# Encoder trunk: RWKV mixer, windowed attention, feed-forward and convolution blocks

A Trainium2 kernel in Tile, and a series of changes to it. Each change is traced through the code, then its result is given.

The kernel runs two encoder layers over a 1024 by 1024 input in two halves of `T` = 512 positions. Dense products run on TensorE with operands that `split` and `weight_part` divide into high and low parts, and Vector and Scalar move the PSUM results to SBUF. `rwkv` works on units of 256 positions and one head pair; the generators `prep`, `stacks`, `invert`, `chain` and `finish` yield so that the work of several units can be interleaved. In that phase PSUM is shared by tags: "d", "w" and "a" have two banks each, "v" and "c" one. The scheduler derives semaphores from tile accesses, keeps the accesses to one bank in code order and grants a slot at a tile's first write; manual edges only group the dense matmuls into runs.

## The inputs

The reference program's inputs, by name, type and shape:

~~~text
x: float32 [1, 1024, 1024]
l0_norm_mix: float32 [1024]
l0_w_in: float32 [1024, 3328]
l0_shift_mu: float32 [1792]
l0_w0: float32 [512]
l0_w2: float32 [64, 512]
l0_a0: float32 [512]
l0_a2: float32 [64, 512]
l0_g2: float32 [128, 512]
l0_k_k: float32 [512]
l0_k_a: float32 [512]
l0_r_k: float32 [512]
l0_lnx_w: float32 [512]
l0_lnx_b: float32 [512]
l0_rel_bias: float32 [8, 257]
l0_w_out: float32 [1024, 1024]
l0_norm_ffn: float32 [1024]
l0_ffn_up: float32 [1024, 4096]
l0_ffn_down: float32 [4096, 1024]
l1_norm_mix: float32 [1024]
l1_pw1: float32 [1024, 2048]
l1_pw1_b: float32 [2048]
l1_dw: float32 [31, 1024]
l1_dw_b: float32 [1024]
l1_ln_w: float32 [1024]
l1_ln_b: float32 [1024]
l1_pw2: float32 [1024, 1024]
l1_pw2_b: float32 [1024]
l1_norm_ffn: float32 [1024]
l1_ffn_up: float32 [1024, 4096]
l1_ffn_down: float32 [4096, 1024]
final_norm: float32 [1024]
~~~

## The kernel

This version passes the check below. Parts that the changes do not touch are left out, as marked.

~~~python
import math
from contextlib import ExitStack, contextmanager, nullcontext
import concourse.bass as bass
import concourse.tile as tile
from concourse import mybir
from concourse._compat import with_exitstack
F32 = mybir.dt.float32
F32R = mybir.dt.float32r
AF = mybir.ActivationFunctionType
ALU = mybir.AluOpType
AX = mybir.AxisListType
P = 128
D = 1024
SEQ = 1024
T = 512
KT = 8
KH = 4
C = 64
RT = 256
NCH = RT // C
RW = 512
DFF = 4096
TAPS = 31
EXTW = 767
KEYS = 640
RING = 768
RWKV_TILES = 14
Q0, K0, V0 = 14, 18, 22
VECS = [
# ... lines 30 to 33 left out
VOFF = {}
# ... lines 35 to 38 left out
NVEC = _o
CONSTS = [("ident", 128), ("bones", 128), ("mask", 128), ("xinit", 128), ("scan1", NCH * (C + 1))]
COFF = {}
# ... lines 42 to 45 left out
NCONST = _o
LINE = 32
RUN = 6, 12, 6
def whole(n):
    return -(-n // LINE) * LINE
@with_exitstack
def encoder_trunk(ctx: ExitStack, tc: tile.TileContext, x, vecs, consts, ext, w2a2, g2, w_in, w_out,
                  up0, dn0, pw1, pw2, up1, dn1, out):
    nc = tc.nc
    PS = bass.MemoryType.PSUM
    cpool = ctx.enter_context(tc.tile_pool(name="cpool", bufs=1))
    xpool = ctx.enter_context(tc.tile_pool(name="xpool", bufs=8))
    spool = ctx.enter_context(tc.tile_pool(name="spool", bufs=8))
    wpool = ctx.enter_context(tc.tile_pool(name="wpool", bufs=2))
    dpool = ctx.enter_context(tc.tile_pool(name="dpool", bufs=2))
    tiny = ctx.enter_context(tc.tile_pool(name="tiny", bufs=1))
    dram = ctx.enter_context(tc.tile_pool(name="dram", bufs=1, space=bass.MemoryType.DRAM))
# ... lines 63 to 67 left out
    def psum(tag):
        return ps[tag].tile([P, T], F32, tag=tag, name=tag)
    @contextmanager
    def banks(**counts):
        with ExitStack() as st:
            for tag, n in counts.items():
                ps[tag] = st.enter_context(tc.tile_pool(name="ps_" + tag, bufs=n, space=PS, reuse_waits="tile"))
            yield
    cst = cpool.tile([P, whole(NCONST)], F32, tag="cst", name="cst")
    nc.scalar.dma_start(cst[:, 0:P], consts[:, 0:P])
    nc.scalar.dma_start(cst[:, P:NCONST], consts[:, P:])
    vec = cpool.tile([P, whole(VOFF["dw"])], F32, tag="vec", name="vec")
    nc.scalar.dma_start(vec[:, 0 : VOFF["dw"]], vecs[:, 0 : VOFF["dw"]])
    def con(name, lo=0, n=None):
        n = dict(CONSTS)[name] if n is None else n
        return cst[:, COFF[name] + lo : COFF[name] + lo + n]
    def v(name, j):
        return vec[:, VOFF[name] + j : VOFF[name] + j + 1]
    ident, bones = con("ident"), con("bones")
    ones = cpool.tile([P, P], F32, tag="ones", name="ones")
    nc.gpsimd.memset(ones[:], 1.0)
    small = cpool.tile([P, LINE], F32, tag="small", name="small")
# ... lines 90 to 96 left out
    OMM = VOFF["dw"]
# ... lines 98 to 102 left out
    offd = cpool.tile([P, 4, 16], F32, tag="offd", name="offd")
# ... lines 104 to 107 left out
    cent = cpool.tile([P, C], F32, tag="cent", name="cent")
    nc.vector.tensor_tensor(out=cent[:], in0=ident[:, 0:C], in1=ident[:, C:P], op=ALU.add)
    nc.vector.tensor_scalar(cent[:], cent[:], -1.0 / C, None, op0=ALU.add)
    sfin = cpool.tile([P, 4, C], F32, tag="sfin", name="sfin")
    nc.gpsimd.memset(sfin[:], 0.0)
    pd = [dram.tile([P, SEQ], F32, tag=f"pd{i}", name=f"pd{i}") for i in range(Q0)]
    vd = dram.tile([SEQ, RW], F32, tag="vd", name="vd")
    ph = {i: dram.tile([P, SEQ], F32, tag=f"ph{i}", name=f"ph{i}") for i in range(Q0, V0)}
    pl = {i: dram.tile([P, SEQ], F32, tag=f"pl{i}", name=f"pl{i}") for i in range(Q0, V0)}
    yd = [dram.tile([P, SEQ], F32, tag=f"yd{i}", name=f"yd{i}") for i in range(KT)]
    xd = [[dram.tile([P, T], F32, tag=f"xd{h}_{i}", name=f"xd{h}_{i}") for i in range(KT)] for h in range(2)]
    level = {"run": 10, "support": 1_000_000, "mixer": 2_000_000, "attn": 3_000_000, "dense": 4_000_000}
    class At:
        def __init__(self, name):
            self.name = name
        def __enter__(self):
            self.save = tc.cur_priority
            tc.cur_priority = level[self.name]
        def __exit__(self, *a):
            level[self.name] = tc.cur_priority
            tc.cur_priority = self.save
    runs = {"n": 0, "size": 1, "head": None}
    def dense(*a, **k):
        lead = runs["n"] % runs["size"] == 0
        with At("dense" if lead else "run"):
            ins = nc.tensor.matmul(*a, **k)
        if lead:
            runs["head"] = ins
        else:
            tc.add_manual_dep(ins.ins, runs["head"].ins.name,
                              mybir.DependencyInfo(mybir.DependencyClass.NoSync, mybir.DependencyReason.DATA),
                              reason="dense steps in runs")
        runs["n"] += 1
    def run_of(n):
        runs.update(n=0, size=n)
    def boost():
        return At("support")
    def tmp(tag="t1"):
        return dpool.tile([P, T], F32, tag=tag, name=tag)
    def split(src, k, scale=None):
        pool = extra[0] if extra[0] is not None and k < 2 else spool
        hi = pool.tile([P, T], F32R, tag="xh", name="xh")
        lo = pool.tile([P, T], F32R, tag="xl", name="xl")
        if scale is None:
            nc.scalar.copy(hi[:], src)
            nc.vector.tensor_tensor(out=lo[:], in0=src, in1=hi[:].bitcast(F32), op=ALU.subtract)
        else:
            nc.scalar.activation(hi[:], src, AF.Copy, scale=scale)
            nc.vector.scalar_tensor_tensor(out=lo[:], in0=src, scalar=scale, in1=hi[:].bitcast(F32),
                                           op0=ALU.mult, op1=ALU.subtract)
        return hi, lo
    ALL = slice(0, T)
    class Stat:
        def __init__(self, pool=None, pre="", ps=None):
            self.acc, self.pool, self.pre, self.ps, self.r = None, pool or dpool, pre, ps or "d", None
        def add(self, src, cols=ALL):
            if self.acc is None:
                self.acc = self.pool.tile([P, T], F32, tag=self.pre + "acc", name="acc", bufs=1)
                nc.scalar.activation(self.acc[:], src, AF.Square)
            else:
                sq = self.pool.tile([P, T], F32, tag=self.pre + "t2", name="t2")
                nc.scalar.activation(sq[:, cols], src[:, cols], AF.Square)
                nc.vector.tensor_tensor(out=self.acc[:, cols], in0=self.acc[:, cols], in1=sq[:, cols], op=ALU.add)
        def sums(self, eps_col=0):
            q = psum("o" if wide[0] and self.ps == "d" else self.ps)
            with At("dense") if wide[0] else nullcontext():
                for j in range(4):
                    nc.tensor.matmul(q[:, j : j + 1], self.acc[:, j * P : (j + 1) * P], ones[:, 0:1], start=True, stop=True)
            c = tiny.tile([P, 4], F32, tag="rc", name="rc", bufs=4)
            nc.vector.tensor_scalar(c[:], q[:, 0:4], 1.0 / D, kc[:, eps_col : eps_col + 1], op0=ALU.mult, op1=ALU.add)
            nc.vector.reciprocal(out=c[:], in_=c[:])
            nc.scalar.activation(c[:], c[:], AF.Sqrt)
            self.part = q, c
        def spread(self):
            q, c = self.part
            with At("dense") if wide[0] else nullcontext():
                for j in range(4):
                    nc.tensor.transpose(q[:, j * P : (j + 1) * P], c[:, j : j + 1].to_broadcast([P, P]), ident)
            self.r = self.pool.tile([P, T], F32, tag=self.pre + "rstd", name="rstd", bufs=1)
            nc.scalar.copy(self.r[:], q[:])
        def rstd(self, eps_col=0):
            if self.r is None:
                self.sums(eps_col)
                self.spread()
            return self.r
    def weight_part(src, n):
        raw = wpool.tile([P, KH, P], F32, tag="wr", name="wr", bufs=4)
        nc.sync.dma_start(raw[:].rearrange("p a b -> p (a b)").rearrange("p (k n) -> p k n", n=n),
                          src.rearrange("(k p) n -> p k n", p=P))
        hi = wb[0].tile([P, KH, P], F32R, tag="wh", name="wh")
        lo = wb[0].tile([P, KH, P], F32R, tag="wl", name="wl")
        nc.scalar.copy(hi[:], raw[:])
        nc.vector.tensor_tensor(out=lo[:], in0=raw[:], in1=hi[:].bitcast(F32), op=ALU.subtract)
        return hi, lo
    def weights(w, row0, m):
        return [weight_part(w[row0 + k0 * P : row0 + (k0 + KH) * P, P * m : P * m + P], P) for k0 in range(0, KT, KH)]
    SPARE = ["d", "d", "a", "a"]
    def gemm(w, row0, mts, rhs, evac, st=None, first=(), taper=False, after=None, halves=False):
        mts = list(mts)
        step = 2 if wide[0] else 1
# ... lines 208 to 215 left out
        def tail():
            with boost():
                for m, c in late_m:
                    after(m, c)
            late_m.clear()
        def flush():
            with boost():
                for m, c, q in held:
                    evac(m, q, c)
            held.clear()
        def get(m):
            if m not in loaded:
                loaded[m] = weights(w, row0, m)
            return loaded[m]
        for i, (grp, cols) in enumerate(units):
# ... lines 231 to 253 left out
            else:
                flush()
            if after is not None:
                late_m += [(m, cols) for m in grp]
        if late_m:
            deferred.append(tail)
    IN_ORDER = [12, 13] + [t for j in range(4) for t in (j, 4 + j, 8 + j)] + list(range(14, 22))
    def load_x(h, xrp, out=None):
        raws = [xrp.tile([P, KT * P], F32, tag="xr", name="xr", bufs=4) for _ in range(4)]
        def fetch(lo, hi):
            for t in range(4):
                nc.sync.dma_start(raws[t][:, lo:hi], x[h * T + t * P : h * T + (t + 1) * P, lo:hi])
# ... lines 266 to 272 left out
        else:
            fetch(0, D)
        xs, rhs = [], []
        st = Stat(pool=out, ps="c")
        for k in range(KT):
            q = psum("w" if k % 2 else "a") if h == 0 else psum("w")
            for t in range(4):
                nc.tensor.transpose(q[:, t * P : (t + 1) * P], raws[t][:, k * P : (k + 1) * P], ident)
            if h == 0:
                rhs.append(split(q[:], k, v("g0", k)))
                xt = xpool.tile([P, T], F32, tag="x", name="x")
                if k % 2:
                    nc.vector.tensor_copy(xt[:], q[:])
                else:
                    nc.scalar.copy(xt[:], q[:])
                xs.append(xt)
            else:
                xt = xrp.tile([P, T], F32, tag="xo", name="xo", bufs=2)
                nc.scalar.copy(xt[:], q[:])
                nc.sync.dma_start(xd[1][k][:], xt[:])
                st.add(xt[:])
        for xt in xs:
            st.add(xt[:])
        return xs, rhs, st, first
    def reload_x(h, lp):
        rhs = []
        with boost():
            for k in range(KT):
                xt = lp.tile([P, T], F32, tag="xo", name="xo", bufs=4)
                nc.sync.dma_start(xt[:], xd[h][k][:])
                rhs.append(split(xt[:], k, v("g0", k)))
        return rhs
    def w_in_gemm(h, rhs, st, first=()):
# ... lines 306 to 326 left out
        for k in range(KT):
# ... lines 328 to 331 left out
            for t, q in enumerate(qs):
                ts = slice(t * P, (t + 1) * P)
                dense(q[:], xh[:, ts], hi, start=(k == 0), stop=False)
                dense(q[:], xl[:, ts], hi, start=False, stop=False)
# ... lines 336 to 341 left out
    def rwkv(h, rp, nbuf):
        keep = {}
        for n, w in (("xdt", C), ("wx", C + 1)):
            t = rp.tile([P, whole(NCH * w)], F32, tag=n, name=n)
            t = keep[n] = t[:, 0 : NCH * w].rearrange("p (c t) -> p c t", t=w)
            nc.gpsimd.memset(t, 0.0)
        for i in range(2):
            t = keep["xt", i] = rp.tile([P, NCH, 2, C], F32, tag=f"xt{i}", name=f"xt{i}")
            nc.gpsimd.memset(t[:], 0.0)
        units = []
        for tb in range(2 * h, 2 * h + 2):
            units += rwkv_block(tb, rp, nbuf, keep)
        n = len(units)
        for i in range(n + 2):
# ... lines 356 to 368 left out
    def rwkv_block(tb, rp, nbuf, keep):
        t0 = tb * RT
        lora_in = {}
        def e(tag="e", bufs=6):
            return rp.tile([P, RT], F32, tag=tag, name=tag, bufs=bufs)
        def load_p(ct):
            t = rp.tile([P, whole(RT + 1)], F32, tag="pt", name="pt", bufs=2)
            if tb == 0:
                nc.gpsimd.memset(t[:, 0:1], 0.0)
                nc.sync.dma_start(t[:, 1 : RT + 1], pd[ct][:, 0:RT])
            else:
                nc.sync.dma_start(t[:, 0 : RT + 1], pd[ct][:, t0 - 1 : t0 + RT])
            return t
        def mix(ct, dst):
            t = load_p(ct)
            d = e()
            nc.scalar.activation(d[:], t[:, 1 : RT + 1], AF.Copy, scale=vec[:, OMM + ct : OMM + ct + 1])
            nc.vector.scalar_tensor_tensor(out=dst, in0=t[:, 0:RT], scalar=v("mu", ct), in1=d[:],
                                           op0=ALU.mult, op1=ALU.add)
        def bank():
            return psum("w")
        def rbank():
            return bank()[:, 0:RT]
        def vbank():
            return psum("v")[:, 0:RT]
        def cbank():
            return psum("c")
        def head_sums(q, src):
            for b in range(RT // P):
                nc.tensor.matmul(q[:, 2 * b : 2 * b + 2], src[:, b * P : (b + 1) * P], bones[:, 0 : C + 1 : C],
                                 start=True, stop=True)
            return tiny.tile([P, 4], F32, tag="hs", name="hs", bufs=3)
        def head_spread(q, r, wide):
            nc.scalar.copy(wide[:].rearrange("p (h c) -> p h c", c=C), r[:].unsqueeze(2).to_broadcast([P, 4, C]))
            for b in range(RT // P):
                nc.tensor.transpose(q[:, b * P : (b + 1) * P], wide[:, b * P : (b + 1) * P], ident)
        def shared():
# ... lines 406 to 408 left out
            sg = rp.tile([P, RT], F32, tag="sg", name="sg", bufs=2)
# ... lines 410 to 413 left out
            for i, s in enumerate((slice(0, C), slice(C, P))):
                o = slice(C - C * i, P - C * i)
                st = lora_in[i] = rp.tile([P, RT], F32R, tag=f"xl{i}", name=f"xl{i}", bufs=1)
                nc.scalar.copy(st[s, :], xwa[s, :])
                nc.vector.tensor_tensor(out=st[o, :], in0=xwa[s, :], in1=st[s, :].bitcast(F32), op=ALU.subtract)
        def prep(hp, u):
# ... lines 420 to 427 left out
            vp = rp.tile([P, RT], F32, tag="vp", name="vp", bufs=nbuf - 1)
# ... lines 429 to 441 left out
            dx = rp.tile([P, whole(NCH * (C + 1))], F32, tag="dx", name="dx", bufs=1)
# ... lines 443 to 447 left out
            dc = tiny.tile([P, NCH], F32, tag="dc", name="dc", bufs=3)
# ... lines 449 to 463 left out
            ar = rp.tile([P, NCH, 2 * C], F32, tag="ar", name="ar", bufs=nbuf)
            nc.vector.scalar_tensor_tensor(out=ar[:, :, 0:C], in0=d3(kkn[:]), scalar=-1.0, in1=dx[:, :, 0:C],
                                           op0=ALU.mult, op1=ALU.mult)
            nc.vector.tensor_tensor(out=ar[:, :, C : 2 * C], in0=d3(r[:]), in1=dx[:, :, 1 : C + 1], op=ALU.mult)
            aa = e()
            nc.vector.scalar_tensor_tensor(out=aa[:], in0=ta[:], scalar=1.0, in1=dinv[:], op0=ALU.add, op1=ALU.mult)
            bk = rp.tile([P, NCH, 2 * C], F32, tag="bk", name="bk", bufs=nbuf - 1)
            for lo, off in ((0, 0), (64, C)):
                s = slice(lo, lo + 64)
                nc.vector.scalar_tensor_tensor(out=bk[s, :, off : off + C], in0=d3(aa[s, :]), scalar=0.5,
                                               in1=d3(kkn[s, :]), op0=ALU.mult, op1=ALU.mult)
            nc.scalar.activation(ta[:], ta[:], AF.Identity, bias=half[:, 12 + hp : 13 + hp],
# ... lines 476 to 478 left out
            for lo, off in ((0, C), (64, 0)):
                s = slice(lo, lo + 64)
                nc.vector.tensor_tensor(out=bk[s, :, off : off + C], in0=d3(kp[s, :]), in1=d3(dinv[s, :]), op=ALU.mult)
            yield
            bon = e()
            nc.vector.scalar_tensor_tensor(out=bon[:], in0=r[:], scalar=v("r_k", hp), in1=kp[:],
                                           op0=ALU.mult, op1=ALU.mult)
            bps = rbank()
            nc.tensor.matmul(bps, bones, bon[:], start=True, stop=True)
            bv = rp.tile([P, RT], F32, tag="bv", name="bv", bufs=nbuf)
            nc.vector.tensor_tensor(out=bv[:], in0=bps, in1=vp[:], op=ALU.mult)
            yield
            g = rp.tile([P, NCH, 2, 2, C], F32, tag="g", name="g", bufs=nbuf)
            mask = con("mask").rearrange("p (k t) -> p k t", k=2).unsqueeze(1).to_broadcast([P, 4, 2, C])
            for q4 in range(NCH // 4):
                mb = [bank(), bank()]
                for j in range(4):
                    c = 4 * q4 + j
                    for hd in range(2):
                        s = slice(64 * hd, 64 * hd + 64)
                        nc.tensor.matmul(mb[hd][:, j * P : (j + 1) * P], bk[s, c, :], ar[s, c, :],
                                         start=True, stop=True)
                for hd in range(2):
                    nc.vector.tensor_tensor(out=g[:, 4 * q4 : 4 * q4 + 4, :, hd, :],
                                            in0=mb[hd][:].rearrange("p (j k t) -> p j k t", k=2, t=C),
                                            in1=mask, op=ALU.mult)
            msc = dram.tile([2, 16, 16, 16], F32, tag=f"msc{tb}{hp}", name="msc")
# ... lines 506 to 510 left out
            nb = rp.tile([P, 16 * 16], F32, tag="nb", name="nb", bufs=nbuf - 1)
            m0 = msc[:]
            for hd in range(2):
                nc.sync.dma_start(nb[C * hd : C * hd + C, :],
                                  bass.AP(tensor=m0.tensor, offset=m0.offset + 4096 * hd,
                                          ap=[[0, 4], [256, 16], [1, 256]]))
            u.update(hp=hp, g=g, ar=ar, bk=bk, vp=vp, dc=dc, bv=bv, nb=nb)
        def invert(u):
            hp, g, nb = u["hp"], u["g"], u["nb"]
            xi = rp.tile([P, 4, 16], F32, tag="xi", name="xi", bufs=1)
# ... lines 521 to 523 left out
            fold = rp.tile([P, 8, 16], F32, tag="pr", name="fold", bufs=1)
# ... lines 525 to 529 left out
            for r in range(8):
                n = 2 * r + 2
                pr = rp.tile([P, 2, 4, 16], F32, tag="pr", name="pr", bufs=1)
                nc.vector.tensor_tensor(out=pr[:, :, :, 0:n],
                                        in0=pairs[:, r, :, 0:n].unsqueeze(2).to_broadcast([P, 2, 4, n]),
                                        in1=xi[:, :, 0:n].unsqueeze(1).to_broadcast([P, 2, 4, n]), op=ALU.mult)
                nc.vector.tensor_reduce(out=xi[:, :, n - 2 : n].rearrange("p j r -> p r j"), in_=pr[:, :, :, 0:n],
                                        op=ALU.add, axis=AX.X)
                if r == 4:
                    yield
            xsc = dram.tile([2, 16, 16, 16], F32, tag=f"xsc{tb}{hp}", name="xsc")
            x0 = xsc[:]
            for hd in range(2):
                nc.sync.dma_start(bass.AP(tensor=x0.tensor, offset=x0.offset + 4096 * hd,
                                          ap=[[64, 4], [256, 16], [1, 64]]),
                                  xi[C * hd : C * hd + C, :, :].rearrange("p a b -> p (a b)"))
            xd16 = keep["xdt"]
            for hd in range(2):
                for b in range(4):
                    p0 = 64 * hd + 16 * b
                    nc.sync.dma_start(xd16[p0 : p0 + 16, :, 16 * b : 16 * b + 16],
                                      xsc[hd, 4 * b : 4 * b + 4, :, :].rearrange("i j r -> j i r"))
            xn = e("e2", 2)
            nc.vector.transpose(out=xn[:], in_=xd16.rearrange("p c t -> p (c t)"))
            blk = lambda a: a.rearrange("p (c t) -> p c t", t=C)
            hs = [slice(0, C), slice(C, P)]
            tq = vbank()
            for c in range(NCH):
                for hd, s in enumerate(hs):
                    nc.tensor.matmul(tq[s, c * C : c * C + C], g[s, c, 0, hd, :], xn[s, c * C : c * C + C],
                                     start=True, stop=True)
            yield
            at = rp.tile([P, RT], F32, tag="at", name="at", bufs=1)
            nc.vector.tensor_tensor(out=blk(at[:]), in0=blk(tq),
                                    in1=offd[:].rearrange("p a b -> p (a b)").unsqueeze(1).to_broadcast([P, NCH, C]),
                                    op=ALU.mult)
            rhs = xd16
            for i in range(3):
                uq = vbank()
                for c in range(NCH):
                    for s in hs:
                        nc.tensor.matmul(uq[s, c * C : c * C + C], at[s, c * C : c * C + C], rhs[s, c, :],
                                         start=True, stop=True)
                yield
                if i < 2:
                    rhs = blk(e("e2", 2)[:])
                    nc.vector.tensor_tensor(out=rhs, in0=blk(uq), in1=xd16, op=ALU.add)
            xt = u["xt"] = keep["xt", hp % 2]
            for hd, s in enumerate(hs):
                nc.vector.tensor_tensor(out=xt[s, :, hd, :], in0=blk(uq)[s, :, :], in1=xd16[s, :, :], op=ALU.add)
        def stacks(u):
            bk, vp = u["bk"], u["vp"]
            bkt = rp.tile([P, NCH, 2, C], F32, tag="bkt", name="bkt", bufs=nbuf - 1)
            vs = rp.tile([P, 2, 2, NCH, C], F32, tag="vs", name="vs", bufs=nbuf - 1)
            u.update(bkt=bkt, vs=vs)
            tp = psum("v")
            for c in range(NCH):
                nc.tensor.transpose(tp[:, c * P : (c + 1) * P], bk[:, c, :], ident)
            nc.scalar.copy(bkt[:].rearrange("p c h t -> p (c h t)"), tp[:])
            yield
            tp = vbank()
            halves = ((0, slice(0, C), slice(C, P)), (1, slice(C, P), slice(0, C)))
            for c in range(NCH):
                for hd, s, o in halves:
                    nc.tensor.matmul(tp[o, c * C : c * C + C], vp[s, c * C : c * C + C], cent[s, :], start=True, stop=True)
            for hd, s, o in halves:
                nc.scalar.copy(vs[o, :, hd, :, :].rearrange("p k c t -> p k (c t)"),
                               tp[o, :].unsqueeze(1).to_broadcast([C, 2, RT]))
            yield
        def late(u):
            g, ar, hp = u["g"], u["ar"], u["hp"]
            for hd in range(2):
                s = slice(64 * hd, 64 * hd + 64)
                nc.scalar.copy(g[s, :, 0, hd, :], ar[s, :, 0:C])
        def chain(u):
            hp, g, ar, dc, bkt, vs, xt = (u[n] for n in ("hp", "g", "ar", "dc", "bkt", "vs", "xt"))
            uv, sv = vs[:, 0, :, :, :], vs[:, 1, :, :, :]
            hs = [slice(0, 64), slice(64, 128)]
            for hd in range(2):
                nc.vector.tensor_copy(sv[hs[hd], hd, 0, :], sfin[hs[hd], hp, :])
            cb = cbank()
            zp, up, sp = cb[:, 0:P], cb[:, 0:C], cb[:, P : 2 * P]
            own = [slice(0, C), slice(C, P)]
            for c in range(NCH):
                nc.tensor.matmul(zp, g[:, c, 0, :, :].rearrange("p h t -> p (h t)"), sv[:, :, c, :], start=True, stop=True)
                zs = rp.tile([P, C], F32, tag="zs", name="zs", bufs=2)
                nc.vector.tensor_copy(zs[hs[0], :], zp[hs[0], own[0]])
                nc.scalar.copy(zs[hs[1], :], zp[hs[1], own[1]])
                nc.tensor.matmul(up, xt[:, c, :, :].rearrange("p h t -> p (h t)"), zs[:], start=True, stop=True)
                nc.vector.tensor_copy(uv[hs[0], 0, c, :], up[hs[0], :])
                nc.scalar.copy(uv[hs[1], 1, c, :], up[hs[1], :])
                sd = rp.tile([P, C], F32, tag="sd", name="sd", bufs=1)
                for hd in range(2):
                    nc.scalar.activation(sd[hs[hd], :], sv[hs[hd], hd, c, :], AF.Copy, scale=dc[hs[hd], c : c + 1])
                nc.tensor.matmul(sp, bkt[:, c, :, :].rearrange("p h t -> p (h t)"), uv[:, :, c, :], start=True, stop=True)
                for hd in range(2):
                    dst = sv[hs[hd], hd, c + 1, :] if c + 1 < NCH else sfin[hs[hd], hp, :]
                    nc.vector.scalar_tensor_tensor(out=dst, in0=sp[hs[hd], own[hd]], scalar=dc[hs[hd], c : c + 1],
                                                   in1=sd[hs[hd], :], op0=ALU.mult, op1=ALU.add)
                yield
            yp = cb[:, RT : 2 * RT]
            chunks = [(c, slice(c * C, c * C + C)) for c in range(NCH)]
            for c, cc in chunks:
                for hd in range(2):
                    nc.tensor.matmul(yp[hs[hd], cc], sv[hs[hd], hd, c, :], ar[hs[hd], c, C : 2 * C],
                                     start=(c == 0), stop=False)
            for c, cc in chunks:
                for hd in range(2):
                    nc.tensor.matmul(yp[hs[hd], cc], uv[:, hd, c, :], g[:, c, 1, hd, :],
                                     start=False, stop=(c == NCH - 1))
            y = e("e3", 2)
            nc.scalar.copy(y[:], yp)
            yield
            u["y"] = y
        def finish(u):
            hp, yc, bv = u["hp"], u["y"], u["bv"]
            sq = e("e3", 2)
            nc.scalar.activation(sq[:], yc[:], AF.Square)
            vq = vbank()
            rs = head_sums(vq, sq)
            nc.scalar.activation(rs[:], vq[:, 0:4], AF.Sqrt, bias=kc[:, 2:3], scale=1.0 / C)
            nc.vector.reciprocal(out=rs[:], in_=rs[:])
            yield
            head_spread(vq, rs, e("e3", 2))
            nc.vector.scalar_tensor_tensor(out=yc[:], in0=yc[:], scalar=v("lnx_w", hp), in1=vq,
# ... lines 655 to 661 left out
        def stage2(u):
            yield from stacks(u)
            yield from invert(u)
            late(u)
        def stage3(u):
            yield from chain(u)
            yield from finish(u)
# ... lines 669 to 673 left out
    def attention(h, ap):
        ql = ap.tile([P, 2, P], F32, tag="ql", name="ql")
        nc.gpsimd.memset(ql[C:P, 0, :], 0.0)
        nc.gpsimd.memset(ql[0:C, 1, :], 0.0)
        for hp in range(4):
            kk = ap.tile([P, 2, RING], F32, tag="kk", name="kk", bufs=1)
            heads = lambda a: a.rearrange("(hd p) t -> p hd t", p=C)
            def load_keys(j, n):
                at = slice(j * P % RING, j * P % RING + n * P)
                src = slice(j * P, (j + n) * P)
                for hd, s in enumerate((slice(0, C), slice(C, P))):
                    o = slice(C - C * hd, P - C * hd)
                    nc.sync.dma_start(kk[s, hd, at], ph[K0 + hp][s, src])
                    nc.sync.dma_start(kk[o, hd, at], pl[K0 + hp][s, src])
            vts = {}
            def keys(j):
                vt = ap.tile([P, P], F32, tag="vt", name="vt", bufs=6)
                nc.sync.dma_start(vt[:], vd[j * P : (j + 1) * P, hp * P : (hp + 1) * P])
                vts[j] = vt
            bias = []
            for hd in range(2):
                b = ap.tile([P, KEYS], F32, tag=f"bias{hd}", name=f"bias{hd}")
# ... lines 696 to 701 left out
            for qi in range(4):
                p = 4 * h + qi
                k0 = max(0, p - 4)
                qq = ap.tile([P, 2, P], F32, tag="qq", name="qq", bufs=2)
# ... lines 706 to 720 left out
                for hd in range(2):
                    pt = ap.tile([P, KEYS], F32, tag="pt", name="pt", bufs=3)
                    st = tiny.tile([P, 8], F32, tag="st", name="st", bufs=4)
                    for i, (lo, hi) in enumerate(cuts):
# ... lines 725 to 729 left out
                        nc.tensor.matmul(sb[:, 0 : hi - lo], ql[:, hd, :].bitcast(F32R), kk[:, hd, ks].bitcast(F32R),
                                         start=False, stop=True)
                        nc.vector.tensor_tensor_reduce(out=pt[:, lo:hi], in0=sb[:, 0 : hi - lo],
                                                       in1=bias[hd][:, b0 + lo : b0 + hi],
# ... lines 734 to 741 left out
                    pr.append(pt)
                pts = []
                for hd in range(2):
                    pT = ap.tile([P, KEYS], F32, tag="pt", name="pT", bufs=3)
                    for j0 in range(0, nkt, 4):
                        q = psum("a")
                        n = min(4, nkt - j0)
                        for j in range(n):
                            nc.tensor.transpose(q[:, j * P : (j + 1) * P], pr[hd][:, (j0 + j) * P : (j0 + j + 1) * P], ident)
                        nc.scalar.copy(pT[:, j0 * P : (j0 + n) * P], q[:, 0 : n * P])
                    pts.append(pT)
                ob = psum("a")
                for j in range(nkt):
                    for hd in range(2):
                        cs = slice(hd * C, hd * C + C)
                        nc.tensor.matmul(ob[cs, 0:P], vts[k0 + j][:, cs], pts[hd][:, j * P : (j + 1) * P],
                                         start=(j == 0), stop=(j == nkt - 1))
                yo = ap.tile([P, P], F32, tag="yo", name="yo", bufs=1)
                nc.vector.tensor_copy(yo[:], ob[:, 0:P])
                nc.gpsimd.dma_start(yd[4 + hp][:, p * P : (p + 1) * P], yo[:])
    def fetch_x(h):
        xs = []
        for k in range(KT):
            t = xpool.tile([P, T], F32, tag="x", name="x")
            nc.sync.dma_start(t[:], xd[h][k][:])
            xs.append(t)
        return xs
    def stash_x(h, xs):
        for k in range(KT):
            nc.gpsimd.dma_start(xd[h][k][:], xs[k][:])
    def residual_gemm(w, row0, rhs, xs, bias=None, last=None, taper=False, after=None, halves=False):
        def evac(m, q, cols):
            if bias is None:
                nc.vector.tensor_tensor(out=xs[m][:, cols], in0=q[:, cols], in1=xs[m][:, cols], op=ALU.add)
            else:
                nc.vector.scalar_tensor_tensor(out=xs[m][:], in0=q[:], scalar=v(bias, m), in1=xs[m][:],
                                               op0=ALU.add, op1=ALU.add)
            if last is not None:
                last(m, cols)
        gemm(w, row0, range(KT), rhs, evac, taper=taper, after=after, halves=halves)
    def norm_collect(xs, gname):
        st = Stat()
        rhs = [None] * KT
        def last(m, cols):
            if gname is not None:
                rhs[m] = split(xs[m][:], m, v(gname, m))
            st.add(xs[m][:], cols)
        return st, rhs, last
    def mixer_out(h, xs, mp):
        with boost():
            rhs = []
            for k in range(KT):
                t = mp.tile([P, T], F32, tag="mh", name="mh")
                nc.sync.dma_start(t[:], yd[k][:, h * T : (h + 1) * T])
                rhs.append(split(t[:], k))
        st, nrhs, last = norm_collect(xs, "g1")
        residual_gemm(w_out, 0, rhs, xs, last=last)
        return nrhs, st
    def ffn(xs, rhs, rst, up, dn, mp, nxt, out_to=None, late=None):
# ... lines 801 to 806 left out
        def evac(m, q, cols):
            rstd = rst.rstd()
            t = tmp("t1")
            nc.vector.scalar_tensor_tensor(out=t[:], in0=q[:], scalar=0.0, in1=rstd[:], op0=ALU.max, op1=ALU.mult)
            sq = tmp("t2")
            nc.scalar.activation(sq[:], t[:], AF.Square)
            hi = mp.tile([P, T], F32R, tag="mh", name="mh")
            nc.scalar.activation(hi[:], t[:], AF.Square)
            lo = mp.tile([P, T], F32R, tag="ml", name="ml")
            nc.vector.tensor_tensor(out=lo[:], in0=sq[:], in1=hi[:].bitcast(F32), op=ALU.subtract)
            mids[m // KT][m % KT] = (hi, lo)
# ... lines 818 to 830 left out
    def glu(h, rhs, st, up):
        us = [None] * KT
        hold = {}
        def evac(m, q, cols):
# ... lines 835 to 839 left out
            else:
# ... lines 841 to 844 left out
                u = up.tile([P, T + TAPS - 1], F32, tag="u", name="u", bufs=8)
# ... lines 846 to 853 left out
    def conv(us, up):
        cs = []
        acc = up.tile([P, T], F32, tag="cmean", name="cmean", bufs=1)
        for j in range(KT):
            c = up.tile([P, T], F32, tag="cv", name="cv", bufs=8)
# ... lines 859 to 869 left out
        return cs, acc
    def conv_norm(cs, acc, up):
        mp = psum("w")
        with At("dense"):
# ... lines 874 to 880 left out
        for j in range(KT):
            nc.vector.scalar_tensor_tensor(out=cs[j][:], in0=cs[j][:], scalar=v("ln_w", j), in1=rs[:],
                                           op0=ALU.mult, op1=ALU.mult)
            nc.scalar.activation(cs[j][:], cs[j][:], AF.Silu, bias=v("ln_b", j))
    def pw2_block(cs, xs):
        with boost():
            rhs = [split(cs[k][:], k) for k in range(KT)]
        st, nrhs, last = norm_collect(xs, "g3")
        residual_gemm(pw2, 0, rhs, xs, bias="pw2_b", last=last)
        return nrhs, st
    class Out:
        def __init__(self, h, xs, op, final):
            self.h, self.xs, self.op, self.final, self.st = h, xs, op, final, None
            self.o = [None] * 8
            self.r = tiny.tile([P, 4], F32, tag="orst", name="orst", bufs=2)
        def add(self, m, cols):
# ... lines 897 to 904 left out
            for t in ts:
                if self.o[4 * c2 + t] is None:
                    self.o[4 * c2 + t] = self.op.tile([P, T + TAPS - 1], F32, tag="u", name="u", bufs=8)
# ... lines 908 to 914 left out
        def finish(self):
            with boost():
                self.write(range(4))
# ... lines 918 to 935 left out
    with banks(d=2, w=2, v=1, c=1, a=2), tc.tile_pool(name="lop", bufs=1) as lop, tc.tile_pool(name="wp1", bufs=4) as wb[0]:
        lora = [lop.tile([P, RW], F32R, tag=f"lora{i}", name=f"lora{i}") for i in range(4)]
        for i in range(2):
            nc.gpsimd.memset(lora[2 + i][C - C * i : P - C * i, :].bitcast(F32), 0.0)
        g2s = lop.tile([P, RW], F32, tag="g2s", name="g2s")
        nc.scalar.dma_start(g2s[:], g2)
        bs = ExitStack()
        bp = bs.enter_context(tc.tile_pool(name="bp", bufs=1, reuse_waits="tile"))
        with tc.tile_pool(name="xrp", bufs=4, reuse_waits="tile") as xrp:
            with boost():
                xa, ra, sa, first = load_x(0, xrp)
                for i, s in enumerate((slice(0, C), slice(C, P))):
                    raw = xrp.tile([P, RW], F32, tag=f"lr{i}", name="lr", bufs=1)
# ... lines 949 to 956 left out
            es = xrp.tile([8, KT * P], F32, tag="xr", name="es", bufs=4)
            nc.sync.dma_start(es[:, 0:EXTW], ext)
            rows = dram.tile([8, EXTW], F32, tag="rows", name="rows")
            nc.sync.dma_start(rows[:], es[:, 0:EXTW])
            extd = []
            for i in range(8):
                t = dram.tile([P, EXTW + 1], F32, tag=f"ext{i}", name=f"ext{i}")
# ... lines 964 to 966 left out
        with ExitStack() as es:
            rp, ap, lp = (es.enter_context(tc.tile_pool(name=n, bufs=1, reuse_waits="tile")) for n in ("rp", "ap", "lp"))
# ... lines 969 to 974 left out
        with tc.tile_pool(name="mp", bufs=8, reuse_waits="tile") as mp, tc.tile_pool(name="rp2", bufs=1, reuse_waits="tile") as rp, tc.tile_pool(name="ap2", bufs=1, reuse_waits="tile") as ap:
# ... lines 976 to 985 left out
    with banks(d=5, w=1, o=2), tc.tile_pool(name="wp2", bufs=8, reuse_waits="tile") as wb[0], tc.tile_pool(name="mp2", bufs=10, reuse_waits="tile") as mp, tc.tile_pool(name="sx", bufs=4, reuse_waits="tile") as extra[0], tc.tile_pool(name="up", bufs=1, reuse_waits="tile") as up:
        dwt = up.tile([P, KT * TAPS], F32, tag="dwt", name="dwt")
        nc.scalar.dma_start(dwt[:], vecs[:, VOFF["dw"] : NVEC])
        halo = up.tile([P, KT, TAPS - 1], F32, tag="halo", name="halo")
# ... lines 990 to 1012 left out
_INS = ["x", "vecs", "consts", "ext", "w2a2", "g2", "w_in", "w_out", "up0", "dn0", "pw1", "pw2", "up1", "dn1"]
_OUTS = [((1024, 1024), "float32")]
# ... lines 1015 to 1050 left out
def kernel(**inputs):
# ... lines 1052 to 1059 left out
    for name in _INS:
        a = _np.ascontiguousarray(data[name])
        arrays[f"in_{name}_dram"] = a
        args.append(nc.dram_tensor(f"in_{name}_dram", a.shape, _mybir.dt.from_np(a.dtype), kind="ExternalInput").ap())
    for i, (shape, dtype) in enumerate(_OUTS):
        dt = _mybir.dt.from_np(_np.dtype(dtype))
        args.append(nc.dram_tensor(f"out_{i}_dram", shape, dt, kind="ExternalOutput").ap())
# ... lines 1067 to 1071 left out
~~~

## The check

Each version is built for the chip and then run in the instruction-level simulator with its race detector on. The run must end, and the outputs must be finite and agree with the reference within bounds. A version can fail by a data race (a PSUM bank conflict among them), a semaphore race, a deadlock, NaN or inf, wrong values, a read of memory that it has not written, or a refusal by the build. The simulator fills memory that was never written with NaN and refuses most reads of bytes that still belong to an earlier tile. Tile gives a tile its slot at its first write; tiles of one tag take their slots in the order in which the code first writes them, while other ready work may be reordered; a deadlock over slots is found when the kernel is built.

## Change 1, to the kernel above

~~~diff
--- before.py
+++ after.py
@@ -138,6 +138,21 @@
                               mybir.DependencyInfo(mybir.DependencyClass.NoSync, mybir.DependencyReason.DATA),
                               reason="dense steps in runs")
         runs["n"] += 1
+    class Visit:
+        def __init__(self, ready=None):
+            self.last, self.ready = None, ready
+        def __call__(self, issue, *a, **k):
+            with At("run") if self.last is not None else nullcontext():
+                ins = issue(*a, **k)
+            if self.last is None and self.ready is not None:
+                tc.add_manual_dep(ins.ins, self.ready.ins.name,
+                                  mybir.DependencyInfo(mybir.DependencyClass.Sync, mybir.DependencyReason.DATA),
+                                  reason="a visit begins when its last bank is free")
+            if self.last is not None:
+                tc.add_manual_dep(ins.ins, self.last.ins.name,
+                                  mybir.DependencyInfo(mybir.DependencyClass.NoSync, mybir.DependencyReason.DATA),
+                                  reason="one visit to an array shape")
+            self.last = ins
     def run_of(n):
         runs.update(n=0, size=n)
     def boost():
@@ -486,18 +501,19 @@
             bps = rbank()
             nc.tensor.matmul(bps, bones, bon[:], start=True, stop=True)
             bv = rp.tile([P, RT], F32, tag="bv", name="bv", bufs=nbuf)
-            nc.vector.tensor_tensor(out=bv[:], in0=bps, in1=vp[:], op=ALU.mult)
+            freed = nc.vector.tensor_tensor(out=bv[:], in0=bps, in1=vp[:], op=ALU.mult)
             yield
             g = rp.tile([P, NCH, 2, 2, C], F32, tag="g", name="g", bufs=nbuf)
             mask = con("mask").rearrange("p (k t) -> p k t", k=2).unsqueeze(1).to_broadcast([P, 4, 2, C])
             for q4 in range(NCH // 4):
                 mb = [bank(), bank()]
+                visit = Visit(freed)
                 for j in range(4):
                     c = 4 * q4 + j
                     for hd in range(2):
                         s = slice(64 * hd, 64 * hd + 64)
-                        nc.tensor.matmul(mb[hd][:, j * P : (j + 1) * P], bk[s, c, :], ar[s, c, :],
-                                         start=True, stop=True)
+                        visit(nc.tensor.matmul, mb[hd][:, j * P : (j + 1) * P], bk[s, c, :], ar[s, c, :],
+                              start=True, stop=True)
                 for hd in range(2):
                     nc.vector.tensor_tensor(out=g[:, 4 * q4 : 4 * q4 + 4, :, hd, :],
                                             in0=mb[hd][:].rearrange("p (j k t) -> p j k t", k=2, t=C),
@@ -553,16 +569,25 @@
             nc.vector.transpose(out=xn[:], in_=xd16.rearrange("p c t -> p (c t)"))
             blk = lambda a: a.rearrange("p (c t) -> p c t", t=C)
             hs = [slice(0, C), slice(C, P)]
-            tq = vbank()
+            tq, tv = vbank(), rbank()
+            visit = Visit()
             for c in range(NCH):
                 for hd, s in enumerate(hs):
-                    nc.tensor.matmul(tq[s, c * C : c * C + C], g[s, c, 0, hd, :], xn[s, c * C : c * C + C],
-                                     start=True, stop=True)
+                    visit(nc.tensor.matmul, tq[s, c * C : c * C + C], g[s, c, 0, hd, :], xn[s, c * C : c * C + C],
+                          start=True, stop=True)
+            vp, vs = u["vp"], u["vs"]
+            for c in range(NCH):
+                for s, o in (hs, hs[::-1]):
+                    visit(nc.tensor.matmul, tv[o, c * C : c * C + C], vp[s, c * C : c * C + C], cent[s, :],
+                          start=True, stop=True)
             yield
             at = rp.tile([P, RT], F32, tag="at", name="at", bufs=1)
             nc.vector.tensor_tensor(out=blk(at[:]), in0=blk(tq),
                                     in1=offd[:].rearrange("p a b -> p (a b)").unsqueeze(1).to_broadcast([P, NCH, C]),
                                     op=ALU.mult)
+            for hd, o in ((0, hs[1]), (1, hs[0])):
+                nc.scalar.copy(vs[o, :, hd, :, :].rearrange("p k c t -> p k (c t)"),
+                               tv[o, :].unsqueeze(1).to_broadcast([C, 2, RT]))
             rhs = xd16
             for i in range(3):
                 uq = vbank()
@@ -578,7 +603,7 @@
             for hd, s in enumerate(hs):
                 nc.vector.tensor_tensor(out=xt[s, :, hd, :], in0=blk(uq)[s, :, :], in1=xd16[s, :, :], op=ALU.add)
         def stacks(u):
-            bk, vp = u["bk"], u["vp"]
+            bk = u["bk"]
             bkt = rp.tile([P, NCH, 2, C], F32, tag="bkt", name="bkt", bufs=nbuf - 1)
             vs = rp.tile([P, 2, 2, NCH, C], F32, tag="vs", name="vs", bufs=nbuf - 1)
             u.update(bkt=bkt, vs=vs)
@@ -586,15 +611,6 @@
             for c in range(NCH):
                 nc.tensor.transpose(tp[:, c * P : (c + 1) * P], bk[:, c, :], ident)
             nc.scalar.copy(bkt[:].rearrange("p c h t -> p (c h t)"), tp[:])
-            yield
-            tp = vbank()
-            halves = ((0, slice(0, C), slice(C, P)), (1, slice(C, P), slice(0, C)))
-            for c in range(NCH):
-                for hd, s, o in halves:
-                    nc.tensor.matmul(tp[o, c * C : c * C + C], vp[s, c * C : c * C + C], cent[s, :], start=True, stop=True)
-            for hd, s, o in halves:
-                nc.scalar.copy(vs[o, :, hd, :, :].rearrange("p k c t -> p k (c t)"),
-                               tp[o, :].unsqueeze(1).to_broadcast([C, 2, RT]))
             yield
         def late(u):
             g, ar, hp = u["g"], u["ar"], u["hp"]
@@ -751,11 +767,12 @@
                         nc.scalar.copy(pT[:, j0 * P : (j0 + n) * P], q[:, 0 : n * P])
                     pts.append(pT)
                 ob = psum("a")
-                for j in range(nkt):
-                    for hd in range(2):
+                visit = Visit()
+                for j in reversed(range(nkt)):
+                    for hd in (1, 0):
                         cs = slice(hd * C, hd * C + C)
-                        nc.tensor.matmul(ob[cs, 0:P], vts[k0 + j][:, cs], pts[hd][:, j * P : (j + 1) * P],
-                                         start=(j == 0), stop=(j == nkt - 1))
+                        visit(nc.tensor.matmul, ob[cs, 0:P], vts[k0 + j][:, cs], pts[hd][:, j * P : (j + 1) * P],
+                              start=(j == nkt - 1), stop=(j == 0))
                 yo = ap.tile([P, P], F32, tag="yo", name="yo", bufs=1)
                 nc.vector.tensor_copy(yo[:], ob[:, 0:P])
                 nc.gpsimd.dma_start(yd[4 + hp][:, p * P : (p + 1) * P], yo[:])
~~~

The change adds Visit, which chains matmuls in prep, invert and attention, moves the vp-by-cent product from stacks into invert on a "w" bank, and reverses attention's ob loop. Two things are to be checked: whether the banks, manual dependencies and chained order in prep and invert always leave an instruction able to proceed, and whether ob's start and stop flags match the order in which its matmuls execute.

Each edge that `Visit` adds runs from an instruction earlier in the code, `freed` or `self.last`, to a later one, so the edges form no circle. "w" has two slots, "v" one. `prep` needs two "w" banks, and `tv` can hold one until its copies into `vs`. Those need a `vs` slot and the `mb` multiplies a `g` slot; an earlier unit's `chain` returns both, on `psum("c")` alone. The `bv` slot behind `freed` comes from `finish`, on "v", whose other users `tp`, `tq` and `uq` are read without any "w" bank. Some instruction can always proceed. `tq` and `tv` are separate banks, and in each a quadrant is fed by one row tile.

The `ob` visit issues `j` from `nkt - 1` down to 0, head 1 before head 0. The first matmul of each head carries `start=(j == nkt - 1)` and clears only the 64 partitions `cs` that it writes; the others add, and `stop=(j == 0)` falls on the last. The sum has the same terms as in ascending order.

Verdict: it passes the check.

Result: the version passed the check.

## Change 2, on top of change 1

~~~diff
--- before.py
+++ after.py
@@ -512,8 +512,8 @@
                     c = 4 * q4 + j
                     for hd in range(2):
                         s = slice(64 * hd, 64 * hd + 64)
-                        visit(nc.tensor.matmul, mb[hd][:, j * P : (j + 1) * P], bk[s, c, :], ar[s, c, :],
-                              start=True, stop=True)
+                        nc.tensor.matmul(mb[hd][:, j * P : (j + 1) * P], bk[s, c, :], ar[s, c, :],
+                                         start=True, stop=True)
                 for hd in range(2):
                     nc.vector.tensor_tensor(out=g[:, 4 * q4 : 4 * q4 + 4, :, hd, :],
                                             in0=mb[hd][:].rearrange("p (j k t) -> p j k t", k=2, t=C),
~~~

The change issues prep's matmuls into mb directly, leaving Visit(freed) constructed there but never called. Two things are to be checked: whether both mb banks can always obtain their "w" slots without the dependency on freed, with tv drawing on the same tag, and whether the mb matmuls, each with start=True and stop=True, give correct g in any order the scheduler picks.

Tag "w" has two slots; in `rwkv`, `wps`, `aps`, `sps`, `bps`, the two `mb` banks and `tv` draw on it. The multiply into `bv` releases `bps`, the multiply into `g` releases an `mb` bank, and the copies into `vs` release `tv`. These readers wait for slots of `bv`, `g` and `vs`, which an earlier unit's `chain` and `finish` return. `chain` uses `psum("c")`, and `finish` uses "v", where `tp`, `tq` and `uq` are read without a "w" bank, since `tv` stands behind `tq` in its visit. If `mb[0]` takes a slot while `bps` holds the other, `mb[1]` waits for the line `freed` names, which needs nothing from `mb`. Both banks are always granted.

Each matmul fills its own columns `j * P : (j + 1) * P`. Head 0 reads partitions 0:64 and writes only `mb[0]`; head 1 reads 64:128 and writes only `mb[1]`, so no two row tiles meet in a bank. A start clears written-bits and leaves earlier columns' data. The multiply into `g` reads the whole bank and so follows all four matmuls, whatever their order.

Verdict: it passes the check.

Result: the version passed the check.

## Change 3, on top of change 1

~~~diff
--- before.py
+++ after.py
@@ -569,7 +569,8 @@
             nc.vector.transpose(out=xn[:], in_=xd16.rearrange("p c t -> p (c t)"))
             blk = lambda a: a.rearrange("p (c t) -> p c t", t=C)
             hs = [slice(0, C), slice(C, P)]
-            tq, tv = vbank(), rbank()
+            pair = psum("v")
+            tq, tv = pair[:, 0:RT], pair[:, RT : 2 * RT]
             visit = Visit()
             for c in range(NCH):
                 for hd, s in enumerate(hs):
~~~

The change places tq and tv in the two halves of one "v" tile, pair, in place of a "v" bank and a "w" bank. Two things are to be checked: whether tq's and tv's matmuls and their vector and scalar reads stay ordered within the one bank, and whether the single "v" slot and the "w" slots can always be granted with pair held across the yield.

`tq` takes columns 0 to 255 of `pair` and `tv` columns 256 to 511, all in one bank. The last `tq` matmul has `hd` = 1: its operands lie at partitions 64:128 and it writes partitions 64:128. The next matmul, the first into `tv`, has `s` = `hs[0]` and `o` = `hs[1]`: its operands lie at partitions 0:64, and it too writes 64:128. Two row tiles thus write the same quadrants of one bank.

Between them stands the `mybir.DependencyClass.NoSync` edge that `Visit` adds. That edge orders the two matmuls without a wait, and every reader of `pair` comes after the `yield`, so no semaphore wait separates them. The Trainium skill's page "PSUM — Partial Sum Buffer" says that different row tiles cannot access one bank at the same time and that software must synchronise them. Issue order alone does not, and the writes race.

The slots themselves hold: the readers of `pair` need `at` and a `vs` slot, and the earlier `chain` that returns the latter runs on `psum("c")`. The collision inside the bank decides.

Verdict: it fails with a data race.

Result: the version failed with a data race.

~~~text
PsumBankConflict: PSUM bank conflict (core 0): PE WRITE(v_1771) and the earlier PE WRITE(v_1771) both use PSUM bank 4, partitions 64-95, and nothing orders them: the earlier instruction is PE instruction #554 and engine PE is only synchronized with PE instructions through #532. PSUM collision: two Tensor Engine matmuls from different row tiles (stationary operands at SBUF partitions 64 and 0, tiling mode 64x64) write the same PSUM bank quadrant (partitions 64-127 and 64-127) without ordering. The PE array runs different row tiles of one tiling mode concurrently; on trn2 this is NRT error 1004 (PSUM_COLLISION) at 4 or more fp32 columns per matmul and silently wrong sums at 1-2 columns. Order the two with a semaphore wait, or put them on different banks. (neuron-cc's scheduler fences such pairs, in a pass concourse does not run; Tile serializes the accesses to each PSUM bank.)
[cut]
~~~

## Change 4, on top of change 1

~~~diff
--- before.py
+++ after.py
@@ -569,25 +569,16 @@
             nc.vector.transpose(out=xn[:], in_=xd16.rearrange("p c t -> p (c t)"))
             blk = lambda a: a.rearrange("p (c t) -> p c t", t=C)
             hs = [slice(0, C), slice(C, P)]
-            tq, tv = vbank(), rbank()
-            visit = Visit()
+            tq = vbank()
             for c in range(NCH):
                 for hd, s in enumerate(hs):
-                    visit(nc.tensor.matmul, tq[s, c * C : c * C + C], g[s, c, 0, hd, :], xn[s, c * C : c * C + C],
-                          start=True, stop=True)
-            vp, vs = u["vp"], u["vs"]
-            for c in range(NCH):
-                for s, o in (hs, hs[::-1]):
-                    visit(nc.tensor.matmul, tv[o, c * C : c * C + C], vp[s, c * C : c * C + C], cent[s, :],
-                          start=True, stop=True)
+                    nc.tensor.matmul(tq[s, c * C : c * C + C], g[s, c, 0, hd, :], xn[s, c * C : c * C + C],
+                                     start=True, stop=True)
             yield
             at = rp.tile([P, RT], F32, tag="at", name="at", bufs=1)
             nc.vector.tensor_tensor(out=blk(at[:]), in0=blk(tq),
                                     in1=offd[:].rearrange("p a b -> p (a b)").unsqueeze(1).to_broadcast([P, NCH, C]),
                                     op=ALU.mult)
-            for hd, o in ((0, hs[1]), (1, hs[0])):
-                nc.scalar.copy(vs[o, :, hd, :, :].rearrange("p k c t -> p k (c t)"),
-                               tv[o, :].unsqueeze(1).to_broadcast([C, 2, RT]))
             rhs = xd16
             for i in range(3):
                 uq = vbank()
@@ -603,7 +594,7 @@
             for hd, s in enumerate(hs):
                 nc.vector.tensor_tensor(out=xt[s, :, hd, :], in0=blk(uq)[s, :, :], in1=xd16[s, :, :], op=ALU.add)
         def stacks(u):
-            bk = u["bk"]
+            bk, vp = u["bk"], u["vp"]
             bkt = rp.tile([P, NCH, 2, C], F32, tag="bkt", name="bkt", bufs=nbuf - 1)
             vs = rp.tile([P, 2, 2, NCH, C], F32, tag="vs", name="vs", bufs=nbuf - 1)
             u.update(bkt=bkt, vs=vs)
@@ -611,6 +602,15 @@
             for c in range(NCH):
                 nc.tensor.transpose(tp[:, c * P : (c + 1) * P], bk[:, c, :], ident)
             nc.scalar.copy(bkt[:].rearrange("p c h t -> p (c h t)"), tp[:])
+            yield
+            tp = vbank()
+            halves = ((0, slice(0, C), slice(C, P)), (1, slice(C, P), slice(0, C)))
+            for c in range(NCH):
+                for hd, s, o in halves:
+                    nc.tensor.matmul(tp[o, c * C : c * C + C], vp[s, c * C : c * C + C], cent[s, :], start=True, stop=True)
+            for hd, s, o in halves:
+                nc.scalar.copy(vs[o, :, hd, :, :].rearrange("p k c t -> p k (c t)"),
+                               tp[o, :].unsqueeze(1).to_broadcast([C, 2, RT]))
             yield
         def late(u):
             g, ar, hp = u["g"], u["ar"], u["hp"]
~~~

The change returns the vp-by-cent product and its copies into vs from invert to stacks on a "v" bank and issues tq's matmuls without Visit, keeping the visits in prep and attention. Two things are to be checked: whether prep's chained mb matmuls can always obtain both "w" banks, and whether vs receives the same halves from vp before chain reads it.

In `prep`, `wps`, `aps`, `sps`, `bps` and the two `mb` banks draw on the two "w" slots. The visit's first matmul waits for `freed`, which has read `bps`, so that bank can be returned. `freed` needs a `bv` slot and the `mb` multiplies need a `g` slot; an earlier unit's `finish` and `chain` return them. `chain` uses `psum("c")`. `finish` uses "v", whose other holders `tp`, `tq` and `uq` are read into `bkt`, `vs`, `at`, `e2` or `xt` without a "w" bank. Nothing that `mb` waits for waits for `mb`, so both banks are granted.

In `stacks`, `vp[0:64]` times `cent` lands in `tp[64:128]` and is copied to `vs[64:128, :, 0]`; `vp[64:128]` lands in `tp[0:64]` and goes to `vs[0:64, :, 1]`. These are the halves that `invert` filled through `tv`, in both planes. Each quadrant of `tp` is written from one row tile, so no two meet there. `chain` writes the other halves itself. Its `zp` matmul reads `sv[:, :, c, :]`, and the tracked reads of `vs` place it after the copies.

Verdict: it passes the check.

Result: the version passed the check.

## Change 5, to the kernel above

~~~diff
--- before.py
+++ after.py
@@ -587,15 +587,6 @@
                 nc.tensor.transpose(tp[:, c * P : (c + 1) * P], bk[:, c, :], ident)
             nc.scalar.copy(bkt[:].rearrange("p c h t -> p (c h t)"), tp[:])
             yield
-            tp = vbank()
-            halves = ((0, slice(0, C), slice(C, P)), (1, slice(C, P), slice(0, C)))
-            for c in range(NCH):
-                for hd, s, o in halves:
-                    nc.tensor.matmul(tp[o, c * C : c * C + C], vp[s, c * C : c * C + C], cent[s, :], start=True, stop=True)
-            for hd, s, o in halves:
-                nc.scalar.copy(vs[o, :, hd, :, :].rearrange("p k c t -> p k (c t)"),
-                               tp[o, :].unsqueeze(1).to_broadcast([C, 2, RT]))
-            yield
         def late(u):
             g, ar, hp = u["g"], u["ar"], u["hp"]
             for hd in range(2):
~~~

The change removes from stacks the matmuls of vp with cent, the copies of their result into vs, and one yield. Two things are to be checked: whether every part of vs that chain's matmuls read through sv and uv is still written beforehand, and whether the order of "v" tiles stays free of a slot deadlock with one yield fewer in stage2.

`uv` and `sv` are the two planes of `vs`, each indexed by partition, head, chunk and column. `chain` writes `sv[hs[hd], hd, 0, :]` from `sfin` and later chunks from `sp`, and it writes `uv[hs[0], 0, c, :]` and `uv[hs[1], 1, c, :]` from `up`. Head 0 is thus written on partitions 0:64 only, and head 1 on 64:128 only. The opposite halves, `vs[64:128, :, 0]` and `vs[0:64, :, 1]`, had the removed copies from `tp` as their only writers.

The first `zp` matmul reads `sv[:, :, c, :]`, all 128 partitions and both heads. At `c` = 0, 64 partitions of each head were never written, half of the 128 by 128 operand. The simulator meets unwritten bytes there, and the contribution of `vp` would be missing in any case.

The "v" order holds: `tp`, `tq` and the three `uq` tiles are each read without a later "v" tile, and `chain` runs on `psum("c")`. The unwritten half of `vs` decides.

Verdict: it reads memory that it has not written, or goes out of bounds.

Result: the version read memory that it had not written, or went out of bounds.

~~~text
RuntimeError: Attempt to read data for sbuf tensor vs_1683 (id: 310) accessed memory that's partially uninitialized
~~~
